# A change to a kernel

A Trainium2 kernel in raw Bass. Each change is traced through the code before it is run; then its result is given, and at the end why.

## The inputs

From the reference program:

~~~python
D_MODEL = 1024
BATCH = 1
SEQ = 256
DEPTH = 2
N_A_LAYERS = DEPTH // 2
N_B_LAYERS = DEPTH - N_A_LAYERS
DIFF_HEADS = 8
DIFF_SUB_DIM = D_MODEL // (2 * DIFF_HEADS)
DIFF_V_DIM = 2 * DIFF_SUB_DIM
SWA_Q_HEADS = 16
SWA_KV_HEADS = 2
SWA_HEAD_DIM = D_MODEL // SWA_Q_HEADS
SWA_GROUP = SWA_Q_HEADS // SWA_KV_HEADS
SWA_KV_WIDTH = SWA_KV_HEADS * SWA_HEAD_DIM
WINDOW = 128
BLOCK = 128
D_FF = 2816
ROPE_THETA = 500000.0
ROT_DIM = SWA_HEAD_DIM // 4
NORM_EPS = 1e-5
kernel_name = "yoco_diffattn_swa_sink_macaron"
_drawn_inputs = setup_inputs
def setup_inputs(seed: int = 0) -> dict:
    key = jax.random.key(seed)
    ks = iter(jax.random.split(key, 40))
    f32 = jnp.float32
    def dense(shape, fan_in):
        return jax.random.normal(next(ks), shape, f32) * (fan_in ** -0.5)
    def gain(shape):
        return 1.0 + 0.02 * jax.random.normal(next(ks), shape, f32)
    def small(shape, s):
        return s * jax.random.normal(next(ks), shape, f32)
    x = jax.random.normal(next(ks), (BATCH, SEQ, D_MODEL), f32)
    offsets = jax.random.randint(next(ks), (BATCH, 1), 0, 4096, dtype=jnp.int32)
    positions = jnp.arange(SEQ, dtype=jnp.int32)[None, :] + offsets
    return {
        "x": x,
        "positions": positions,
        "ln_ffn1": gain((DEPTH, D_MODEL)),
        "ffn1_w_gate": dense((DEPTH, D_MODEL, D_FF), D_MODEL),
        "ffn1_w_up": dense((DEPTH, D_MODEL, D_FF), D_MODEL),
        "ffn1_w_down": dense((DEPTH, D_FF, D_MODEL), D_FF),
        "ln_mix": gain((DEPTH, D_MODEL)),
        "ln_ffn2": gain((DEPTH, D_MODEL)),
        "ffn2_w_gate": dense((DEPTH, D_MODEL, D_FF), D_MODEL),
        "ffn2_w_up": dense((DEPTH, D_MODEL, D_FF), D_MODEL),
        "ffn2_w_down": dense((DEPTH, D_FF, D_MODEL), D_FF),
        "a_w_qkv": dense((N_A_LAYERS, D_MODEL, 3 * D_MODEL), D_MODEL),
        "a_w_o": dense((N_A_LAYERS, D_MODEL, D_MODEL), D_MODEL),
        "a_lambda_q1": small((N_A_LAYERS, DIFF_SUB_DIM), 0.1),
        "a_lambda_k1": small((N_A_LAYERS, DIFF_SUB_DIM), 0.1),
        "a_lambda_q2": small((N_A_LAYERS, DIFF_SUB_DIM), 0.1),
        "a_lambda_k2": small((N_A_LAYERS, DIFF_SUB_DIM), 0.1),
        "a_subln": gain((N_A_LAYERS, DIFF_V_DIM)),
        "b_w_q": dense((N_B_LAYERS, D_MODEL, D_MODEL), D_MODEL),
        "b_b_q": small((N_B_LAYERS, D_MODEL), 0.02),
        "b_sinks": small((N_B_LAYERS, SWA_Q_HEADS), 0.5),
        "b_w_o": dense((N_B_LAYERS, D_MODEL, D_MODEL), D_MODEL),
        "b_b_o": small((N_B_LAYERS, D_MODEL), 0.02),
        "kv_norm": gain((D_MODEL,)),
        "kv_w_k": dense((D_MODEL, SWA_KV_WIDTH), D_MODEL),
        "kv_b_k": small((SWA_KV_WIDTH,), 0.02),
        "kv_w_v": dense((D_MODEL, SWA_KV_WIDTH), D_MODEL),
        "kv_b_v": small((SWA_KV_WIDTH,), 0.02),
        "final_norm": gain((D_MODEL,)),
    }
def setup_inputs(seed=0):
    import zlib
    import numpy as np
    out = dict(_drawn_inputs(seed))
    spreads = {}
    factors = {'ln_ffn1': 4.238,
     'ln_ffn2': 6.343,
     'a_subln': 4.293,
     'b_b_q': 8.0,
     'b_sinks': 28.689,
     'b_b_o': 31.84,
     'kv_norm': 8.0,
     'kv_b_k': 59.708,
     'kv_b_v': 35.688,
     'final_norm': 7.506}
    for name, (base, spread) in spreads.items():
        noise = np.random.default_rng([zlib.crc32(name.encode()), seed]).standard_normal(out[name].shape)
        drawn = base * np.exp(spread * noise) if base else spread * noise
        out[name] = __import__('jax').numpy.asarray(drawn.astype(out[name].dtype))
    for name, factor in factors.items():
        out[name] = (out[name] * factor).astype(out[name].dtype)
    return out
~~~

## The kernel

This version passes the check below. Parts that the changes do not touch are left out, as marked.

~~~python
import math
from contextlib import ExitStack
import numpy as np
import concourse.bass as bass
from concourse import mybir
F32 = mybir.dt.float32
F32R = mybir.dt.float32r
BF16 = mybir.dt.bfloat16
I32 = mybir.dt.int32
ALU = mybir.AluOpType
ACT = mybir.ActivationFunctionType
AX = mybir.AxisListType
P = 128
D = 1024
# ... lines 15 to 17 left out
NPOS = SEQ // P
BANK = 512
# ... lines 20 to 29 left out
HEADS = 8
HD = 64
ROT = 16
KVW = 128
# ... lines 34 to 36 left out
SCALE = HD ** -0.5
MASKED = -3.0e38
U_FFN1_0 = 0
U_QKV = U_FFN1_0 + FFN_UNITS
# ... lines 41 to 50 left out
class Tally:
# ... lines 52 to 55 left out
    def next(self, key):
        self.n[key] = self.n.get(key, 0) + 1
        return self.last(key)
    def last(self, key):
        n = self.n.get(key, 0)
        if self.turn is not None and key in self.per_turn:
            return self.turn * self.per_turn[key] + n
        return n
    def enter(self, turn, per_turn):
        self.turn, self.per_turn, self.before = turn, per_turn, dict(self.n)
    def leave(self, turns):
        for key in set(self.n) | set(self.per_turn):
            grew = self.n.get(key, 0) - self.before.get(key, 0)
# ... lines 69 to 79 left out
def trunk(nc, a, out):
    with ExitStack() as ctx:
        def sb(name, shape, dt=F32):
            return ctx.enter_context(nc.sbuf_tensor(name, shape, dt))
        def sem(name):
            return ctx.enter_context(nc.semaphore(name))
# ... lines 86 to 90 left out
        with nc.sbuf_tensor("att_1", [P, FT * SEQ], F32) as att_1:
# ... lines 92 to 106 left out
        sinks = sb("sinks", [P, 2 * HEADS])
        negsink = sb("negsink", [P, 2 * HEADS])
# ... lines 109 to 113 left out
        inv_freq = sb("inv_freq", [P, ROT // 2])
        ang = sb("ang", [P, NPOS, ROT // 2])
        turns = sb("turns", [P, NPOS, ROT // 2])
        whole = sb("whole", [P, NPOS, ROT // 2])
        half_sin = sb("half_sin", [P, NPOS, ROT // 2])
        cos2 = sb("cos2", [P, NPOS, 2, ROT // 2])
# ... lines 120 to 126 stand in the diff
        ss_part = sb("ss_part", [P, 2])
# ... lines 128 to 134 stand in the diff
        sink_e = sb("sink_e", [P, NPOS, HEADS, 2])
        coef = sb("coef", [P, NPOS, HEADS])
        oss = sb("oss", [P, NPOS, HEADS])
        oms = sb("oms", [P, NPOS, HEADS])
        orstd = sb("orstd", [P, NPOS, HEADS])
        kvb = shared[:, 0:512].rearrange("p (t n) -> p t n", t=NPOS)
# ... lines 141 to 160 left out
        qT = att_2[:, 2 * D:4 * D].rearrange("p (k s) -> p k s", k=HEADS)
        kT_a = [f[:, 4 * D:5 * D].rearrange("p (k s) -> p k s", k=HEADS // 2) for f in (att_1, att_2)]
        pT = att_1[:, 0:2 * D].rearrange("p (r n) -> p r n", r=2)
        kv_xn = h[:, :, :].rearrange("p a n -> p (a n)")
        probs = [silu[:, :, :, :].rearrange("p a b n -> p (a b n)"),
                 h[:, :, :].rearrange("p a n -> p (a n)")]
        bank = [ctx.enter_context(nc.psum_tensor(f"bank{b}", [P, BANK], F32)) for b in range(8)]
# ... lines 168 to 181 left out
        s_filled = sem("s_filled")
        s_read = [sem(f"s_read{b}") for b in range(8)]
        s_ident = sem("s_ident")
        s_mask = sem("s_mask")
# ... lines 186 to 210 left out
        s_wo_half = sem("s_wo_half")
        s_unit_half = sem("s_unit_half")
        s_ss = sem("s_ss")
        s_rstd = sem("s_rstd")
        s_xn = sem("s_xn")
        s_dve = sem("s_dve")
# ... lines 217 to 222 stand in the diff
        s_scaled = sem("s_scaled")
        s_oss = sem("s_oss")
        s_orstd = sem("s_orstd")
        s_on = sem("s_on")
        s_bo = sem("s_bo")
        s_kdup = sem("s_kdup")
# ... lines 229 to 237 left out
        def own(pos):
            return slice(P * pos, P * (pos + 1))
        def per_bank(pos):
            return BANK // (P * (pos + 1))
        def rounds(pos):
            return HEADS // per_bank(pos)
        def pair(r):
            return (4, 5) if r % 2 == 0 else (6, 7)
# ... lines 246 to 251 stand in the diff
        MOVES = ["ln_mix_0", "ln_ffn2_0", "kv_norm", "ln_mix_1", "ln_ffn2_1"]
        FIRST_MOVES = ["ln_mix_0", "ln_mix_1", "ln_ffn2_1"]
        def move_no(name, pos):
            return (FIRST_MOVES if pos == 0 else MOVES).index("kv_norm" if name == "ln_ffn1_1" else name)
        SECOND_ORDER = ["ln_mix_0", "ln_ffn2_0", "ln_ffn1_1", "kv_norm", "ln_mix_1", "ln_ffn2_1"]
        def y_count(name, pos, j):
# ... lines 258 to 314 left out
        filled = {}
        FILLED_PER_TURN = 2
        taken = {}
        def in_sbuf(eng, key):
            b, n = taken[key]
            eng.wait_ge(s_read[b], n)
# ... lines 321 to 330 left out
        def _(pe):
            uses = [0] * 8
            count = [0]
            def take(b, turn=None):
                if turn is not None:
                    pe.wait_ge(s_read[b], turn + uses[b])
                elif uses[b]:
                    pe.wait_ge(s_read[b], uses[b])
                uses[b] += 1
            def fill(mm, key):
                mm.then_inc(s_filled, 1)
                count[0] += 1
                filled[key] = count[0]
# ... lines 344 to 440 left out
            def ffn(f, u0, name, next_name):
# ... lines 442 to 523 left out
                if next_name:
                    if f == 0:
                        pe.wait_ge(s_gain_rows, 16 * len(RAW))
                        take(6)
                        fill(nc.tensor.transpose(bank[6][:, 0:6 * KT], gain_rows, ident[0:6 * KT, 0:6 * KT]), ("gains",))
# ... lines 529 to 536 left out
            def kv_pass(pos):
# ... lines 538 to 544 left out
                for kt in range(KT):
                    cols = slice(w * kt, w * (kt + 1))
                    for i, (xs, ws) in enumerate(((hT_hi, hi), (hT_hi, lo), (hT_lo, hi))):
                        mm = nc.tensor.matmul(bank[b][:, 0:w], xs[:, kt, own(pos)], ws[:, cols],
                                              start=(kt == 0 and i == 0), stop=(kt == KT - 1 and i == 2))
                if pos == 0:
                    mm.then_inc(s_used, 1)
                else:
                    fill(mm, ("kv",))
            def scores(layer, pos, r):
# ... lines 555 to 575 stand in the diff
            def p_transposes(layer, pos, r):
                n, nk = per_bank(pos), pos + 1
                if layer == 0:
                    pe.wait_ge(s_mix, round_no(pos, r) + 1)
                    transposes(tiles(a_mix[:, r % 2, :], 0), pair(r)[1], ("pT", 0, pos, r, 1))
                    return
                view = probs[r % 2].rearrange("p (i c k q) -> p i c k q", i=n, c=2, k=nk)
                for c, b in enumerate(pair(r)):
                    pe.wait_ge(s_scaled, 2 * round_no(pos, r) + c + 1)
                    transposes([view[:, i, c, k, :] for i in range(n) for k in range(nk)], b,
                               ("pT", 1, pos, r, c))
            def values(pos, r):
                n, nk = per_bank(pos), pos + 1
                in_sbuf(pe, ("pT", 0, pos, r, 1))
                if r % (rounds(pos) // 2) == 0:
                    in_sbuf(pe, ("qkv", 2, 2 * r // rounds(pos), pos))
                for i in range(n):
                    head = n * r + i
                    j = head // 4
                    if head % 4 == 0:
                        take(acc(pos, j))
                    for k in range(nk):
                        mm = nc.tensor.matmul(bank[acc(pos, j)][:, KVW * (head % 4):KVW * (head % 4 + 1)],
                                              pT[:, r % 2, P * (nk * i + k):P * (nk * i + k + 1)],
                                              v_a[:, k, KVW * head:KVW * (head + 1)],
                                              start=(k == 0), stop=(k == nk - 1))
                    if head % 4 == 3:
                        fill(mm, ("o", 0, pos, j))
                        note(("o", 0, pos, j), acc(pos, j))
            def turned_values(pos, r):
                n, nk = per_bank(pos), pos + 1
                j, first_head = n * r // 4, n * r % 4
                b = o_bank(1, pos, j)
                for c in range(2):
                    in_sbuf(pe, ("pT", 1, pos, r, c))
                if first_head == 0:
                    take(b)
                for i in range(0, n, 2):
                    at = P * (first_head + i)
                    for k in range(nk):
                        for c in range(2):
                            p = pT[:, r % 2, BANK * c:BANK * (c + 1)].rearrange("p (i k q) -> p i k q", i=n, k=nk)
                            mm = nc.tensor.matmul(
                                bank[b][HD * c:HD * (c + 1), at:at + 2 * P].rearrange("p (i q) -> p i q", i=2),
                                kvb[:, k, KVW + HD * j:KVW + HD * (j + 1)], p[:, i:i + 2, k, :],
                                start=(k == 0), stop=(k == nk - 1), skip_group_check=True)
                if first_head + n == 4:
                    fill(mm, ("oT", 1, pos, j))
# ... lines 624 to 627 left out
            def projected(layer, u_wo, i, pos, part=None):
                def low_parts():
                    in_sbuf(pe, ("oT", layer, pos, i // 2))
# ... lines 631 to 634 left out
            def attend_0():
# ... lines 636 to 639 left out
                scores(0, 1, 2)
# ... lines 641 to 643 left out
                scores(0, 1, 3)
# ... lines 645 to 662 left out
            def attend_1():
# ... lines 664 to 666 left out
                in_sbuf(pe, ("qT_b", 1, 0))
                scores(1, 1, 0)
# ... lines 669 to 672 left out
                scores(1, 1, 1)
                p_transposes(1, 1, 0)
                wo(1, 0)
                scores(1, 1, 2)
                p_transposes(1, 1, 1)
                turned_values(1, 0)
                scores(1, 1, 3)
# ... lines 680 to 693 left out
            def warm(n):
                for _ in range(n):
                    nc.tensor.transpose(bank[3][:, 0:P], ident[:, :], ident[:, :])
# ... lines 697 to 699 left out
            fill(nc.tensor.transpose(bank[2][:, 0:KT], first_rows, ident[0:KT, 0:KT]), ("first",))
# ... lines 701 to 714 left out
            def qk_ready(pos):
                for which in range(2):
                    for j in range(2):
                        in_sbuf(pe, ("qkT", which, pos, j))
            for part in range(3):
                u0 = U_QKV + 4 * part
                for pos in range(NPOS):
                    for i in range(4):
# ... lines 723 to 729 left out
                        if (part, pos, i) == (1, 0, 3):
                            qk_transposes(0, 0)
                        if (part, pos, i) == (1, 1, 0):
                            qk_transposes(0, 1)
                        if part < 2:
                            continue
# ... lines 736 to 742 stand in the diff
                        if (pos, i) == (0, 2):
                            qk_transposes(1, 1)
                        if (pos, i) == (1, 0):
                            p_transposes(0, 0, 0)
                        if (pos, i) == (1, 1):
                            values(0, 0)
                            p_transposes(0, 0, 1)
                            qk_ready(1)
                            scores(0, 1, 0)
                        if (pos, i) == (1, 2):
                            values(0, 1)
                            scores(0, 1, 1)
# ... lines 755 to 758 left out
            for pos in range(NPOS):
                for i in range(4):
# ... lines 761 to 773 left out
                    if (pos, i) == (1, 0):
                        in_sbuf(pe, ("kT",))
                        in_sbuf(pe, ("qT_b", 0, 0))
                        q_transposes(0, 1, 6)
                        scores(1, 0, 0)
                    if (pos, i) == (1, 1):
                        in_sbuf(pe, ("qT_b", 0, 1))
                        scores(1, 0, 1)
# ... lines 782 to 786 left out
        def _(sp):
            def load(u, parts, turn=None):
# ... lines 789 to 791 left out
                for i, (dst, src) in enumerate(parts):
# ... lines 793 to 827 left out
            def ffn(f, u0, name, w_gate, w_up, w_down, l, *vectors):
                gate = w_gate[l].rearrange("(k p) f -> p k f", p=P)
                up = w_up[l].rearrange("(k p) f -> p k f", p=P)
                def unit(u, half, col, turn=None):
                    dst = raw[:, slot(u), :].rearrange("p (k g c) -> p k g c", k=4, g=2)
                    load(u, [(dst[:, :, i, :], w[:, 4 * half:4 * half + 4, bass.ds(col, CH)])
                             for i, w in enumerate((gate, up))], turn)
# ... lines 835 to 913 left out
            def vector(name):
                src = {"b_b_q": a["b_b_q"][0:1], "b_b_o": a["b_b_o"][0:1], "final_norm": a["final_norm"].unsqueeze(0)}[name]
# ... lines 916 to 918 left out
                sp.dma_start(vec[:, n, :], src.to_broadcast([P, D])).then_inc(s_vec[n], 16)
            def load_x(pos, j):
                cols = slice(BANK * j, BANK * (j + 1))
# ... lines 922 to 928 left out
            load(U_KV, [(dst[:, :, i, :], a[w].rearrange("(k p) n -> p k n", p=P))
                        for i, w in enumerate(("kv_w_k", "kv_w_v"))])
# ... lines 931 to 940 left out
        def _(pool):
            t = Tally()
            def link(ins):
                ins.then_inc(s_pool, 1)
                pool.wait_ge(s_pool, t.next("pool"))
            link(nc.gpsimd.memset(ident[:, :], 0.0))
            nc.gpsimd.affine_select(out=ident[:, :], in_=ident[:, :], compare_op=ALU.not_equal, fill=1.0,
                                    base=0, pattern=[[-1, P]], channel_multiplier=1).then_inc(s_ident, 1)
            nc.gpsimd.memset(mhalf[:, :], -0.5).then_inc(s_ident, 1)
            pool.wait_ge(s_ident, 2)
            def norm_scale(pos):
                pool.wait_ge(s_ss, t.next("ss"))
                link(nc.gpsimd.tensor_scalar(ms[:, pos:pos + 1], ss[:, pos:pos + 1], 1.0 / D, EPS,
                                             ALU.mult, ALU.add))
                nc.gpsimd.tensor_tensor(rstd[:, pos:pos + 1], ms[:, pos:pos + 1], mhalf[:, 0:1],
# ... lines 956 to 965 stand in the diff
            nc.gpsimd.affine_select(out=mask_b[:, 0, :], in_=mask_b[:, 0, :], compare_op=ALU.is_gt, fill=MASKED,
                                    base=0, pattern=[[1, P]], channel_multiplier=-1).then_inc(s_mask, 1)
            for i in range(ROT // 2):
                freq = float(np.float32(THETA ** (-2.0 * i / ROT)))
                nc.gpsimd.memset(inv_freq[:, i:i + 1], freq).then_inc(s_pool, 1)
                t.next("pool")
            pool.wait_ge(s_last_hT[1], 16 * H_READS)
            for pos in range(NPOS):
                pool.dma_start(pos_i[:, pos:pos + 1], a["positions"][0, own(pos)].unsqueeze(1)).then_inc(s_pos, 16)
            for i, name in enumerate(("a_lambda_q1", "a_lambda_k1", "a_lambda_q2", "a_lambda_k2")):
                pool.dma_start(lams[:, i, :], a[name][0:1].to_broadcast([P, HD])).then_inc(s_small, 16)
            pool.dma_start(gsub[:, :], a["a_subln"][0:1].to_broadcast([P, KVW])).then_inc(s_small, 16)
            pool.dma_start(sinks[:, :], a["b_sinks"][0:1].to_broadcast([P, 2 * HEADS])).then_inc(s_small, 16)
            for i, name in enumerate(("kv_b_k", "kv_b_v")):
                pool.dma_start(bkv[:, KVW * i:KVW * (i + 1)],
                               a[name].unsqueeze(0).to_broadcast([P, KVW])).then_inc(s_small, 16)
            for i, name in enumerate(RAW):
# ... lines 983 to 987 left out
            link(nc.gpsimd.tensor_copy(pos_f[:, :], pos_i[:, :]))
            for pos in range(NPOS):
                link(nc.gpsimd.tensor_scalar(ang[:, pos, :], inv_freq[:, :], pos_f[:, pos:pos + 1], None, ALU.mult))
            NEAREST = 1.5 * 2.0 ** 23
            for unit in (4096.0, 1.0):
                link(nc.gpsimd.tensor_scalar(turns[:, :, :], ang[:, :, :], 1.0 / (2 * math.pi * unit), NEAREST,
                                             ALU.mult, ALU.add))
                link(nc.gpsimd.tensor_scalar(turns[:, :, :], turns[:, :, :], -NEAREST, None, ALU.add))
                for part in split_2pi():
                    link(nc.gpsimd.tensor_scalar(whole[:, :, :], turns[:, :, :], part * unit, None, ALU.mult))
                    link(nc.gpsimd.tensor_tensor(ang[:, :, :], ang[:, :, :], whole[:, :, :], ALU.subtract))
# ... lines 999 to 1002 left out
            link(nc.gpsimd.tensor_tensor(lamp, pairs[:, :, 0, :], pairs[:, :, 1, :], ALU.mult))
            w = HD // 2
            while w:
                dst = lamd[:, :].unsqueeze(2) if w == 1 else lamp[:, :, 0:w]
                ins = nc.gpsimd.tensor_tensor(dst, lamp[:, :, 0:w], lamp[:, :, w:2 * w], ALU.add)
                if w > 1:
                    link(ins)
                w //= 2
            ins.then_inc(s_lamd, 1)
            nc.gpsimd.tensor_scalar(gsub[:, :], gsub[:, :], 1.0 - LAMBDA_INIT, None, ALU.mult).then_inc(s_table, 1)
            nc.gpsimd.tensor_scalar(negsink[:, :], sinks[:, :], -1.0, None, ALU.mult).then_inc(s_table, 1)
            pool.wait_ge(s_trig, 2)
            link(nc.gpsimd.tensor_tensor(turns[:, :, :], half_sin[:, :, :], half_sin[:, :, :], ALU.mult))
            link(nc.gpsimd.tensor_scalar(cos2[:, :, 0, :], turns[:, :, :], -2.0, 1.0, ALU.mult, ALU.add))
            nc.gpsimd.tensor_copy(cos2[:, :, 1, :], cos2[:, :, 0, :]).then_inc(s_table, 1)
            nc.gpsimd.tensor_scalar(sin2[:, :, 0, :], sin2[:, :, 1, :], -1.0, None, ALU.mult).then_inc(s_table, 1)
            pool.wait_ge(s_lame, 1)
            link(nc.gpsimd.tensor_tensor(neglam[:, :], lame[:, 1:2], lame[:, 0:1], ALU.subtract))
            nc.gpsimd.tensor_scalar(neglam[:, :], neglam[:, :], -LAMBDA_INIT, None, ALU.add).then_inc(s_table, 1)
            def rope(view, n, pos):
                half = ROT // 2
                c = cos2[:, pos, :, :].rearrange("p a b -> p (a b)").unsqueeze(1).to_broadcast([P, n, ROT])
                straight, crossed = rot[:, 0, 0:n, :], rot[:, 1, 0:n, :]
                if t.last("rope"):
                    pool.wait_ge(s_rope, t.last("rope"))
                nc.gpsimd.tensor_tensor(straight, view[:, :, 0:ROT], c, ALU.mult).then_inc(s_pool, 1)
                t.next("pool")
                for i in range(2):
                    nc.gpsimd.tensor_tensor(crossed[:, :, half * i:half * (i + 1)],
                                            view[:, :, half * (1 - i):half * (2 - i)],
                                            sin2[:, pos, i:i + 1, :].to_broadcast([P, n, half]),
                                            ALU.mult).then_inc(s_pool, 1)
                    t.next("pool")
                pool.wait_ge(s_pool, t.last("pool"))
                return nc.gpsimd.tensor_tensor(view[:, :, 0:ROT], straight, crossed, ALU.add)
# ... lines 1038 to 1040 left out
            for which, view in enumerate((q_a, k_a)):
                for pos in range(NPOS):
                    for j in range(2):
                        in_sbuf(pool, ("qkv", which, j, pos))
                        cols = slice(BANK * j, BANK * (j + 1))
                        rope(view[:, pos, cols].rearrange("p (g d) -> p g d", d=HD), HEADS, pos).then_inc(s_rope, 1)
                        t.next("rope")
            def sub_norm_scale(pos, j):
                heads = slice(4 * j, 4 * j + 4)
                pool.wait_ge(s_oss, half_no(pos, j))
                link(nc.gpsimd.tensor_scalar(oms[:, pos, heads], oss[:, pos, heads], 1.0 / (2 * HD), EPS,
                                             ALU.mult, ALU.add))
                nc.gpsimd.tensor_tensor(orstd[:, pos, heads], oms[:, pos, heads], mhalf[:, 0:4],
# ... lines 1054 to 1061 left out
            for pos in range(NPOS):
                in_sbuf(pool, ("kv", pos))
                keys = kvb[:, pos, 0:KVW].rearrange("p (g d) -> p g d", d=HD)
                link(rope(keys, 2, pos))
                for e in range(2):
                    ins = nc.gpsimd.tensor_copy(kdup[:, pos, :, e, :], keys)
                ins.then_inc(s_kdup, 1)
            norm_scale(0)
            norm_scale(1)
            for pos in range(NPOS):
                for j in range(2):
                    in_sbuf(pool, ("q_b", j, pos))
                    cols = slice(BANK * j, BANK * (j + 1))
                    rope(xn[:, pos, cols].rearrange("p (g d) -> p g d", d=HD), HEADS, pos).then_inc(s_rope, 1)
# ... lines 1076 to 1082 left out
        def _(act):
# ... lines 1084 to 1097 left out
            def junk_free():
                for key, done in (("ss", s_ss), ("oss", s_oss)):
                    if t.last(key):
                        act.wait_ge(done, t.last(key))
# ... lines 1102 to 1120 left out
            def landed_hi(name, pos, j):
                act.wait_ge(s_x_landed[pos][j], 16 * H_READS * (move_no(name, pos) + 1))
                for kt in range(4 * j, 4 * j + 4):
                    nc.scalar.activation(squares(x_parts(name)[0], pos, kt), landed_tile(pos, kt), ACT.Copy,
                                         scale=gain_column(name, kt)).then_inc(s_land_hi[pos], 1)
            def ffn(f, u0, name, aside=None):
                def silu_gate(pos, j, g, turn=None):
                    if pos == 0:
                        n = filled["gu", f, g, j]
                        act.wait_ge(s_filled, n if turn is None else turn * FILLED_PER_TURN + n)
# ... lines 1131 to 1133 left out
                    nc.scalar.activation(silu_of(pos, j, g), bank[acc(pos, j)][:, 0:CH], ACT.Silu,
                                         scale=rstd[:, pos:pos + 1]).then_inc(s_silu, 1)
# ... lines 1136 to 1201 left out
            def boundary(key, u0, name):
                square(0, key)
                split(u0)
                if name == "ln_mix_0":
                    in_sbuf(act, ("gains",))
# ... lines 1207 to 1210 left out
                split(u0 + 3)
                square(1, key)
            def copy_bank(dst, b, sem_full, n, scale=1.0):
                act.wait_ge(sem_full, n)
                return nc.scalar.activation(dst, bank[b][:, :], ACT.Copy, scale=scale)
            def transposed(dst, b, key):
# ... lines 1217 to 1236 stand in the diff
                    transposed(pT[:, r % 2, at:at + BANK], pair(r)[c], ("pT", layer, pos, r, c))
            def first_split(kt):
                part = [kt0 <= kt < kt1 for kt0, kt1 in FIRST_PARTS].index(True)
                act.wait_ge(first_full(part), 32)
                nc.scalar.activation(tile_of(w_hi, kt), tile_of(raw, kt), ACT.Copy
                                     ).then_inc(s_hi if kt % 4 == 3 else s_part_hi, 1)
            def first_hi(pos, j):
                in_sbuf(act, ("xT", "ln_ffn1_0", pos, j))
# ... lines 1245 to 1263 left out
            def tables():
                act.wait_ge(s_fold, 1)
                nc.scalar.activation(half_sin[:, :, :], ang[:, :, :], ACT.Sin, scale=0.5).then_inc(s_trig, 1)
                nc.scalar.activation(sin2[:, :, 1, :], ang[:, :, :], ACT.Sin).then_inc(s_trig, 1)
                act.wait_ge(s_lamd, 1)
                nc.scalar.activation(lame[:, :], lamd[:, :], ACT.Exp).then_inc(s_lame, 1)
            ffn(0, U_FFN1_0, "ln_ffn1_0", tables)
            boundary(("down", 0), U_QKV, "ln_mix_0")
            def projection(part, pos, j, dst):
                if part == 0:
                    act.wait_ge(s_rstd, rstd_count("ln_mix_0", pos))
                scale = rstd[:, pos:pos + 1]
                if pos == 0:
                    ins = copy_bank(dst, acc(0, j), s_filled, filled["qkv", part, j], scale)
                else:
                    ins = copy_bank(dst, acc(1, j), s_used, U_QKV + 4 * part + 2 * j + 2, scale)
                ins.then_inc(s_read[acc(pos, j)], 1)
# ... lines 1281 to 1317 left out
            def o_squares(pos, j):
                in_sbuf(act, ("o", 0, pos, j))
                junk_free()
                t.next("oss")
                for head in range(4 * j, 4 * j + 4):
                    ins = nc.scalar.activation(junk[:, KVW * head:KVW * (head + 1)],
                                               xn[:, pos, KVW * head:KVW * (head + 1)], ACT.Square,
                                               accum_out=oss[:, pos, head:head + 1])
                ins.then_inc(s_oss, 1)
            def o_hi(layer, pos, j):
                act.wait_ge(s_filled, filled["oT", layer, pos, j])
# ... lines 1329 to 1405 left out
            act.wait_ge(s_ss, t.last("ss"))
# ... lines 1407 to 1413 left out
            nc.scalar.activation(xn[:, 1, 0:BANK], xn[:, 1, 0:BANK], ACT.Copy, scale=rstd[:, 1:2]).then_inc(s_last, 1)
# ... lines 1415 to 1417 left out
        def _(dve):
            t = Tally()
            def link(ins):
                ins.then_inc(s_dve, 1)
                dve.wait_ge(s_dve, t.next("dve"))
# ... lines 1423 to 1434 left out
            def x_gained(name, key, last=True):
                for j, b in enumerate(x_banks(0)):
                    dve.wait_ge(s_filled, filled[("xT", *key, j)])
                    nc.vector.tensor_tensor(y_of(name, j).rearrange("p (t s) -> p t s", t=4),
                                            bank[b][:, :].rearrange("p (t s) -> p t s", t=4),
                                            gain_of(name, j).unsqueeze(2).to_broadcast([P, 4, P]),
                                            ALU.mult).then_inc(s_read[b] if last else s_y, 1)
# ... lines 1442 to 1447 left out
            def landed_lo(name, pos):
                hi, lo = x_parts(name)
                for kt in range(KT):
                    dve.wait_ge(s_land_hi[pos], hi_count(name, pos, kt))
                    ins = nc.vector.scalar_tensor_tensor(out=squares(lo, pos, kt), in0=landed_tile(pos, kt),
# ... lines 1453 to 1455 left out
                    if kt % 4 == 3:
                        ins.then_inc(s_y_lo[pos], 1)
            def residual_turned(key, pos, scale, u_last, u_between=None):
                if pos == 0:
                    dve.wait_ge(s_filled, filled[key])
                else:
                    dve.wait_ge(s_used, u_last + 1)
                for j in range(2):
                    cols = slice(BANK * j, BANK * (j + 1))
                    nc.vector.scalar_tensor_tensor(out=x[:, pos, cols], in0=bank[acc(pos, j)][:, :], scalar=scale,
                                                   in1=x[:, pos, cols], op0=ALU.mult,
                                                   op1=ALU.add).then_inc(s_read[acc(pos, j)], 1)
                    in_sbuf(dve, (*key, pos, j))
                    if pos == 0 and key == ("wo", 1):
                        dve.wait_ge(s_filled, filled["pT", 1, 1, 2 + j, 1])
# ... lines 1471 to 1475 left out
            def residual(key, pos, scale, u_last):
                if pos == 0:
                    dve.wait_ge(s_filled, filled[key])
                else:
                    dve.wait_ge(s_used, u_last + 1)
                for j in range(2):
                    cols = slice(BANK * j, BANK * (j + 1))
                    nc.vector.scalar_tensor_tensor(out=x[:, pos, cols], in0=bank[acc(pos, j)][:, :], scalar=scale,
                                                   in1=x[:, pos, cols], op0=ALU.mult,
                                                   op1=ALU.add).then_inc(s_read[acc(pos, j)], 1)
            def boundary(key, u_last, u0, name, scale=0.5):
                residual_turned(key, 0, scale, u_last)
                if name == "ln_mix_0":
                    dve.wait_ge(s_filled, filled["gains",])
                    nc.vector.tensor_copy(gains[:, :], bank[6][:, 0:6 * KT]).then_inc(s_read[6], 1)
# ... lines 1491 to 1500 left out
            def add_bias(dst, pos, b, w, bias):
                nc.vector.scalar_tensor_tensor(out=dst, in0=bank[b][:, 0:w], scalar=rstd[:, pos:pos + 1], in1=bias,
                                               op0=ALU.mult, op1=ALU.add).then_inc(s_read[b], 1)
            def ffn(f, u0, name):
                def mul(pos, j, g=0):
                    dve.wait_ge(s_silu, t.next("silu"))
                    b = acc(pos, j)
                    nc.vector.scalar_tensor_tensor(out=h[:, pos, CH * j:CH * (j + 1)], in0=bank[b][:, CH:2 * CH],
                                                   scalar=rstd[:, pos:pos + 1], in1=silu_of(pos, j, g),
                                                   op0=ALU.mult, op1=ALU.mult).then_inc(s_read[b], 1)
                def h_turned(pos, g, turn=0):
                    b, n = taken["gu", f, g, 1, pos]
                    dve.wait_ge(s_read[b], n + turn)
# ... lines 1514 to 1516 left out
                def h_lo(pos, g, turn=0):
                    dve.wait_ge(s_hipart, t.next("hipart"))
# ... lines 1519 to 1523 left out
                def h_last_turned(pos):
                    b, n = taken["gu", f, H_BLOCKS, 0, pos]
                    dve.wait_ge(s_read[b], n)
# ... lines 1527 to 1529 left out
                def h_last_lo(pos):
                    dve.wait_ge(s_hipart, t.next("hipart"))
# ... lines 1532 to 1535 left out
                def turn_of(g, turn=None):
# ... lines 1537 to 1549 left out
                    if g == 0 and name == "ln_ffn1_1":
                        dve.wait_ge(s_filled, filled["kv",])
# ... lines 1552 to 1590 left out
                split(u0 + 26)
                h_lo(1, 4)
                for i in range(27, 30):
                    split(u0 + i)
                h_last_lo(0)
                h_last_lo(1)
                for i in range(30, 33):
# ... lines 1598 to 1622 stand in the diff
                                                    op0=ALU.mult, op1=ALU.mult))
                p = probs[r % 2].rearrange("p (i c k) -> p i c k", i=n, c=2)
                for i in range(n):
                    head = n * r + i
                    ins = nc.vector.scalar_tensor_tensor(out=a_mix[:, r % 2, keys * i:keys * (i + 1)],
                                                         in0=p[:, i, 1, :], scalar=coef[:, pos, head:head + 1],
                                                         in1=p[:, i, 0, :], op0=ALU.mult, op1=ALU.add)
                ins.then_inc(s_mix, 1)
# ... lines 1631 to 1643 stand in the diff
            def output(pos, j):
                heads, b = slice(4 * j, 4 * j + 4), acc(pos, j)
                dve.wait_ge(s_filled, filled["o", 0, pos, j])
                w, r = 2 * HD, rden[:, pos, heads, 0]
                n = BANK // w
                nc.vector.tensor_tensor(
                    xn[:, pos, BANK * j:BANK * (j + 1)].rearrange("p (n d) -> p n d", n=n),
                    bank[b][:, :].rearrange("p (n d) -> p n d", n=n),
                    r.unsqueeze(2).to_broadcast([P, n, w]), ALU.mult).then_inc(s_read[b], 1)
            def sub_norm(pos, j):
                dve.wait_ge(s_orstd, half_no(pos, j))
                for head in range(4 * j, 4 * j + 4):
                    o = xn[:, pos, KVW * head:KVW * (head + 1)]
                    ins = nc.vector.scalar_tensor_tensor(out=o, in0=o, scalar=orstd[:, pos, head:head + 1],
                                                         in1=gsub[:, :], op0=ALU.mult, op1=ALU.mult)
                ins.then_inc(s_on, 1)
            def o_lo(layer, pos, j):
                b = o_bank(layer, pos, j)
                dve.wait_ge(s_o_hi, o_count(layer, pos, j))
                nc.vector.tensor_tensor(xT_lo[:, 4 * j:4 * j + 4, own(pos)],
                                        bank[b][:, :].rearrange("p (k s) -> p k s", k=4),
                                        xT_hi[:, 4 * j:4 * j + 4, own(pos)].bitcast(F32),
                                        ALU.subtract).then_inc(s_read[b], 1)
# ... lines 1667 to 1691 left out
            def first_gained(pos, j):
                b = x_banks(pos)[j]
                dve.wait_ge(s_filled, filled["xT", "ln_ffn1_0", pos, j])
                nc.vector.tensor_tensor(xn[:, pos, BANK * j:BANK * (j + 1)].rearrange("p (k s) -> p k s", k=4),
                                        bank[b][:, :].rearrange("p (k s) -> p k s", k=4),
                                        first[:, 4 * j:4 * j + 4].unsqueeze(2).to_broadcast([P, 4, P]),
                                        ALU.mult).then_inc(s_read[b], 1)
            def first_lo(pos, j):
                dve.wait_ge(s_hipart, t.next("hipart"))
                tile = slice(4 * j, 4 * j + 4)
# ... lines 1702 to 1712 left out
            dve.wait_ge(s_filled, filled["first",])
            nc.vector.tensor_copy(first, bank[2][:, 0:KT]).then_inc(s_first, 1)
# ... lines 1715 to 1769 left out
            x_gained("kv_norm", ("down", 1), last=False)
# ... lines 1771 to 1785 left out
            def queries(pos, j):
                cols = slice(BANK * j, BANK * (j + 1))
                if pos == 0:
                    dve.wait_ge(s_filled, filled["q_b", j])
                else:
                    dve.wait_ge(s_used, U_WQ + 2 * j + 2)
# ... lines 1792 to 1798 stand in the diff
                                        ALU.add).then_inc(s_earg, 1)
            def biased(pos):
                vo, n = vec_of("b_b_o")
                dve.wait_ge(s_vec[vo], n)
                nc.vector.tensor_tensor(x[:, pos, :], x[:, pos, :], vec[:, vo, :], ALU.add).then_inc(s_bo, 1)
            def heads_maxima(pos, r):
                maxima(1, pos, r)
# ... lines 1806 to 1838 left out
            nc.vector.scalar_tensor_tensor(out=xn[:, 0, :], in0=x[:, 0, :], scalar=rstd[:, 0:1], in1=vec[:, v, :],
                                           op0=ALU.mult, op1=ALU.mult).then_inc(s_xn, 1)
            for j in range(2):
                cols = slice(BANK * j, BANK * (j + 1))
                if j == 0:
                    dve.wait_ge(s_filled, filled["down", 3, 0])
                else:
                    dve.wait_ge(s_used, N_UNITS)
                nc.vector.scalar_tensor_tensor(out=x[:, 1, cols], in0=bank[acc(1, j)][:, :], scalar=0.5,
                                               in1=x[:, 1, cols], op0=ALU.mult, op1=ALU.add).then_inc(s_res, 1)
                if j == 0:
                    dve.wait_ge(s_res, 1)
                    nc.vector.tensor_tensor(xn[:, 1, cols], x[:, 1, cols], vec[:, v, cols],
                                            ALU.mult).then_inc(s_last_gained, 1)
            dve.wait_ge(s_part_ss, 2)
            nc.vector.tensor_scalar(ms[:, 1:2], ss_part[:, 0:1], ss_part[:, 1:2], EPS, ALU.add,
                                    ALU.add).then_inc(s_part_ss, 1)
            dve.wait_ge(s_rstd, rstd_count("final_norm", 1))
            nc.vector.scalar_tensor_tensor(out=xn[:, 1, BANK:D], in0=x[:, 1, BANK:D], scalar=rstd[:, 1:2],
                                           in1=vec[:, v, BANK:D], op0=ALU.mult, op1=ALU.mult).then_inc(s_xn, 1)
# ... lines 1859 to 1875 left out
~~~

## The check

Each version is built for the chip and then run in the instruction-level simulator with its race detector on. The run must end, and the outputs must be finite and agree with the reference within bounds. A version can fail by a data race, a semaphore race, a deadlock, NaN or inf, wrong values, a read of memory that it has not written, or a refusal by the build. The simulator fills memory that was never written with NaN and refuses most reads of bytes that still belong to an earlier tile. The race detector takes semaphore waits and drains, with what follows from them, as order. Queue order serves between TensorE's matmuls and transposes, except in the row-tile case below; on another engine it does not order a compute instruction's write after an earlier compute instruction's read, whatever the distance. It also counts as data races, when nothing orders them, two engines on one PSUM bank and 32-partition quadrant, reads included; two matmuls from different row tiles of one tiling mode into one bank and quadrant; and two Pool instructions in which different Q7 cores both read or both write the same 16 partitions, the cores being counted from each operand's start partition. A wait on an engine's compute instruction covers its earlier compute instructions. Most reads of SBUF or PSUM bytes last written under another tensor's name are refused, padding included.

## Change 1, to the kernel above

~~~diff
--- before.py
+++ after.py
@@ -120,7 +120,6 @@
         sin2 = sb("sin2", [P, NPOS, 2, ROT // 2])
         rot = sb("rot", [P, 2, 2 * HEADS, ROT])
         ident = sb("ident", [P, P])
-        identb = sb("identb", [P, P], BF16)
         mask_a = sb("mask_a", [P, 2, P], BF16)
         mask_b = sb("mask_b", [P, 2, P], BF16)
         ss = sb("ss", [P, NPOS])
@@ -128,7 +127,6 @@
         ms = sb("ms", [P, NPOS])
         rstd = sb("rstd", [P, NPOS])
         mhalf = sb("mhalf", [P, HEADS])
-        mx = sb("mx", [P, NPOS, HEADS, 2])
         negm = sb("negm", [P, NPOS, HEADS, 2])
         den = sb("den", [P, NPOS, HEADS, 2])
         rden = sb("rden", [P, NPOS, HEADS, 2])
@@ -217,6 +215,7 @@
         s_pool = sem("s_pool")
         s_rope = sem("s_rope")
         s_negm = sem("s_negm")
+        s_exp = sem("s_exp")
         s_mix = sem("s_mix")
         s_earg = sem("s_earg")
         s_esink = sem("s_esink")
@@ -246,6 +245,12 @@
         def round_no(pos, r):
             return r + pos * rounds(0)
         ROUNDS = rounds(0) + rounds(1)
+        def negm_count(layer, pos, r, c, i):
+            alone = per_bank(pos) - 1
+            before = 20 * layer + 12 * pos + 2 * alone * r
+            return before + alone * c + i + 1
+        def exp_count(layer, pos, r, c):
+            return 2 * (ROUNDS * layer + round_no(pos, r)) + c + 1
         NORMS = ["ln_ffn1_0", "ln_mix_0", "ln_ffn2_0", "kv_norm", "ln_ffn1_1", "ln_mix_1", "ln_ffn2_1",
                  "final_norm"]
         RAW = ["ln_mix_0", "ln_ffn2_0", "kv_norm", "ln_ffn1_1", "ln_mix_1", "ln_ffn2_1"]
@@ -555,21 +560,15 @@
                 if layer == 1 and pos == 1 and r == 2:
                     in_sbuf(pe, ("qT_b", 1, 1))
                 n, keys = per_bank(pos), P * (pos + 1)
-                mask = mask_a if layer == 0 else mask_b
-                first_block = 1 if layer == 0 else 1 - pos
-                masked = P * (2 - first_block)
-                mask = mask[:, first_block:2, :].rearrange("p b k -> p (b k)").unsqueeze(1).to_broadcast([P, n, masked])
                 for b in pair(r):
                     take(b)
-                    nc.tensor.matmul(bank[b][:, :].rearrange("p (n k) -> p n k", n=n)[:, :, keys - masked:keys],
-                                     identb[:, :], mask, start=True, stop=False, skip_group_check=True)
                 for i in range(n):
                     head = n * r + i
                     for c, b in enumerate(pair(r)):
                         rows = slice(HD * c, HD * (c + 1))
                         kT = kT_a[head // 4][rows, head % 4, 0:keys] if layer == 0 else kT_b[rows, head // 4, 0:keys]
                         mm = nc.tensor.matmul(bank[b][:, keys * i:keys * (i + 1)], qT[rows, head, own(pos)], kT,
-                                              start=False, stop=(i == n - 1), skip_group_check=True)
+                                              start=(i == 0), stop=(i == n - 1), skip_group_check=True)
                         if i == n - 1:
                             fill(mm, ("scores", layer, pos, r, c))
                             note(("scores", layer, pos, r, c), b)
@@ -736,7 +735,6 @@
                         if (pos, i) == (0, 0):
                             qk_transposes(1, 0)
                         if (pos, i) == (0, 1):
-                            pe.wait_ge(s_mask, 4)
                             qk_ready(0)
                             scores(0, 0, 0)
                             scores(0, 0, 1)
@@ -956,10 +954,8 @@
                                         ALU.pow).then_inc(s_rstd, 1)
             norm_scale(0)
             norm_scale(1)
-            for m in (identb[:, :], mask_a[:, :, :], mask_b[:, :, :]):
+            for m in (mask_a[:, :, :], mask_b[:, :, :]):
                 link(nc.gpsimd.memset(m, 0.0))
-            nc.gpsimd.affine_select(out=identb[:, :], in_=identb[:, :], compare_op=ALU.not_equal, fill=1.0,
-                                    base=0, pattern=[[-1, P]], channel_multiplier=1).then_inc(s_mask, 1)
             for m in (mask_a, mask_b):
                 nc.gpsimd.affine_select(out=m[:, 1, :], in_=m[:, 1, :], compare_op=ALU.is_ge, fill=MASKED,
                                         base=0, pattern=[[-1, P]], channel_multiplier=1).then_inc(s_mask, 1)
@@ -1217,20 +1213,23 @@
                 copy_bank(dst, b, s_filled, filled[key]).then_inc(s_read[b], 1)
             def exps(layer, pos, r):
                 sinks_of = slice(per_bank(pos) * r, per_bank(pos) * (r + 1))
-                act.wait_ge(s_negm, ROUNDS * layer + round_no(pos, r) + 1)
                 n, keys = per_bank(pos), P * (pos + 1)
                 p = probs[r % 2].rearrange("p (i c k) -> p i c k", i=n, c=2)
-                for c, b in enumerate(pair(r)):
+                for c in range(2):
                     for i in range(n):
                         head = n * r + i
                         if layer == 1 and (c, i) == (1, 0):
                             act.wait_ge(s_earg, round_no(pos, r) + 1)
                             e = sink_e[:, pos, sinks_of, :]
                             nc.scalar.activation(e, e, ACT.Exp).then_inc(s_esink, 1)
-                        ins = nc.scalar.activation(p[:, i, c, :], bank[b][:, keys * i:keys * (i + 1)], ACT.Exp,
-                                                   bias=negm[:, pos, head, c:c + 1], scale=SCALE,
+                        if i < n - 1:
+                            act.wait_ge(s_negm, negm_count(layer, pos, r, c, i))
+                        else:
+                            in_sbuf(act, ("scores", layer, pos, r, c))
+                        ins = nc.scalar.activation(p[:, i, c, :], p[:, i, c, :], ACT.Exp,
+                                                   bias=negm[:, pos, head, c:c + 1], scale=-1.0,
                                                    accum_out=den[:, pos, head, c:c + 1])
-                    ins.then_inc(s_read[b], 1)
+                    ins.then_inc(s_exp, 1)
             def p_transposed(layer, pos, r):
                 for c in (1,) if layer == 0 else (0, 1):
                     at = 0 if layer == 0 else BANK * c
@@ -1598,25 +1597,26 @@
                     split(u0 + i)
             def maxima(layer, pos, r):
                 n, keys = per_bank(pos), P * (pos + 1)
-                heads = slice(n * r, n * (r + 1))
+                mask = (mask_a, mask_b)[layer][:, 1 - pos:2, :].rearrange("p b k -> p (b k)")
+                if (layer, pos, r) == (0, 0, 0):
+                    dve.wait_ge(s_mask, 3)
+                p = probs[r % 2].rearrange("p (i c k) -> p i c k", i=n, c=2)
+                if layer == 1 and r >= 2:
+                    dve.wait_ge(s_filled, filled["pT", layer, pos, r - 2, 1])
+                elif layer == 1 and pos == 1:
+                    dve.wait_ge(s_filled, filled["pT", layer, 0, r, 1])
                 for c, b in enumerate(pair(r)):
                     dve.wait_ge(s_filled, filled["scores", layer, pos, r, c])
-                    nc.vector.tensor_reduce(mx[:, pos, heads, c], bank[b][:, :].rearrange("p (i k) -> p i k", i=n),
-                                            AX.X, ALU.max).then_inc(s_dve, 1)
-                    t.next("dve")
-                dve.wait_ge(s_dve, t.last("dve"))
-                if layer == 0:
-                    ins = nc.vector.tensor_scalar(negm[:, pos, heads, :], mx[:, pos, heads, :], -SCALE, None, ALU.mult)
-                else:
-                    sink = negsink[:, :].rearrange("p (h c) -> p h c", c=2)
-                    ins = nc.vector.scalar_tensor_tensor(out=negm[:, pos, heads, :], in0=mx[:, pos, heads, :],
-                                                         scalar=-SCALE, in1=sink[:, heads, :],
-                                                         op0=ALU.mult, op1=ALU.min)
-                ins.then_inc(s_negm, 1)
+                    for i in range(n):
+                        head = n * r + i
+                        least = -MASKED if layer == 0 else negsink[:, 2 * head + c:2 * head + c + 1]
+                        ins = nc.vector.tensor_tensor_reduce(p[:, i, c, :], bank[b][:, keys * i:keys * (i + 1)], mask,
+                                                             -SCALE, least, ALU.add, ALU.min, negm[:, pos, head, c:c + 1])
+                        ins.then_inc(s_negm if i < n - 1 else s_read[b], 1)
             def combine(pos, r):
                 n, keys = per_bank(pos), P * (pos + 1)
                 heads = slice(n * r, n * (r + 1))
-                in_sbuf(dve, ("scores", 0, pos, r, 1))
+                dve.wait_ge(s_exp, exp_count(0, pos, r, 1))
                 link(nc.vector.reciprocal(rden[:, pos, heads, :], den[:, pos, heads, :]))
                 link(nc.vector.scalar_tensor_tensor(out=coef[:, pos, heads], in0=den[:, pos, heads, 0],
                                                     scalar=neglam[:, 0:1], in1=rden[:, pos, heads, 1],
@@ -1631,13 +1631,13 @@
             def scaled(pos, r):
                 n, keys = per_bank(pos), P * (pos + 1)
                 heads = slice(n * r, n * (r + 1))
+                p = probs[r % 2].rearrange("p (i c k) -> p i c k", i=n, c=2)
                 dve.wait_ge(s_esink, round_no(pos, r) + 1)
-                in_sbuf(dve, ("scores", 1, pos, r, 1))
-                link(nc.vector.tensor_tensor(den[:, pos, heads, :], den[:, pos, heads, :],
-                                             sink_e[:, pos, heads, :], ALU.add))
-                link(nc.vector.reciprocal(rden[:, pos, heads, :], den[:, pos, heads, :]))
-                p = probs[r % 2].rearrange("p (i c k) -> p i c k", i=n, c=2)
                 for c in range(2):
+                    dve.wait_ge(s_exp, exp_count(1, pos, r, c))
+                    link(nc.vector.tensor_tensor(den[:, pos, heads, c], den[:, pos, heads, c],
+                                                 sink_e[:, pos, heads, c], ALU.add))
+                    link(nc.vector.reciprocal(rden[:, pos, heads, c], den[:, pos, heads, c]))
                     nc.vector.tensor_tensor(p[:, :, c, :], p[:, :, c, :],
                                             rden[:, pos, heads, c].unsqueeze(2).to_broadcast([P, n, keys]),
                                             ALU.mult).then_inc(s_scaled, 1)
@@ -1792,7 +1792,7 @@
                 dve.wait_ge(s_rstd, rstd_count("ln_mix_1", pos))
                 add_bias(xn[:, pos, cols], pos, acc(pos, j), BANK, vec[:, v, cols])
             def sink_minus_max(pos, r):
-                dve.wait_ge(s_negm, ROUNDS + round_no(pos, r) + 1)
+                in_sbuf(dve, ("scores", 1, pos, r, 1))
                 heads = slice(per_bank(pos) * r, per_bank(pos) * (r + 1))
                 nc.vector.tensor_tensor(sink_e[:, pos, heads, :], negm[:, pos, heads, :],
                                         sinks[:, :].rearrange("p (h c) -> p h c", c=2)[:, heads, :],
~~~

### Trace

**1. The diff in order.**
- `identb` and `mx` go; semaphore `s_exp` is added.
- New helpers are `negm_count` and `exp_count`.
- PE `scores`: the mask matmul goes, and `start=(i == 0)` arrives. The wait `s_mask, 4` goes.
- Pool: the `identb` memset and select go.
- ACT `exps`: reads `p` in SBUF in place, with new waits, and increments `s_exp`.
- DVE `maxima`: one `tensor_tensor_reduce` per head into `p` and `negm`. It increments `s_negm` or `s_read[b]`.
- DVE `combine`, `scaled` and `sink_minus_max` have changed waits.

**2. PSUM start flags.** At pos 0, n=4 and keys=128; at pos 1, n=2 and keys=256. Do the heads after the first add onto stale data? `start=(i == 0)` clears the bits of the whole 2 KiB bank over the written quadrants, per the Trainium skill's PSUM page. Heads i=1..3 then find clear bits on disjoint columns and overwrite. The c=0 and c=1 matmuls come from different row tiles but go to different banks, (4,5) or (6,7). All 512 columns are written.

**3. Arithmetic.** The reduce gives `p = (score + mask) * -SCALE`, and `negm` is the minimum of those values and `least`.
- Layer 0: `least` is 3e38, so `negm` is minus the scaled maximum.
- Layer 1: `least` is `-sink`, so `negm` is min(-max, -sink), as the removed code computed.
- The activation is exp(-p + negm), which equals exp(SCALE*s - max). A masked element is p = 3.75e37, finite, and gives exp = 0.
- SCALE is 1/8, so the stored product loses nothing.

**4. Mask slices.** `[:, 1 - pos:2, :]` is 128 columns at pos 0 and 256 at pos 1, matching `keys`. In layer 0 at pos 1 it includes `mask_a[:, 0, :]`, which was not used before. It holds the memset zero from `link(nc.gpsimd.memset(m, 0.0))`, and no select touches it. `mask_b` block 0 is used at pos 1 as before.

**5. `s_mask`.** The increments left are `mask_a` block 1, `mask_b` block 1 and `mask_b` block 0, which is 3. DVE waits for 3 before its first mask read, which covers the linked memsets. The removed PE wait guarded only operands PE no longer reads. Pool reaches these instructions right after the first norms, so no cycle forms.

**6. `negm_count`.** Per round the alone-counted heads are 2·3=6 at pos 0 and 2·1=2 at pos 1. A layer totals 2·6+4·2=20.
- First, (0,0,0,0,0): 1.
- Middle, (0,1,2,1,0): 12+4+1+0+1=18. By hand: 12, rounds 0 and 1 give 4, and c=0 gives 1, so the next is 18.
- Last, (1,1,3,1,0): 20+12+6+1+1=40.
The order of calls is that of the old `ROUNDS * layer + round_no`. The last head of each c is awaited through `s_read[b]`, which that head itself increments.

**7. `s_read` ownership.** Each score use of a bank still gets one increment, now from DVE. PE `take(b)` waits for `uses[b]`, so increment n+1 cannot precede n even though ACT makes the pT ones. ACT no longer touches the score bank, so a pT transpose after the DVE read meets no reader.

**8. `exp_count`.** Two increments per round: (0,0,0,0) is 1, and (1,1,3,1) is 2·11+2=24. That equals two per round over 12 rounds. `combine` waits for c=1, which covers c=0. `scaled` waits per c.

**9. DVE now writes `p`: write after read in layer 0.** Does `maxima(0, 1, 0)` overwrite `probs[0]` while `combine(0, 0)`, also on DVE, still counts as reading it? DVE queue order gives nothing. `combine` ends with `s_mix`; PE `p_transposes(0,0,0)` waits `s_mix >= 1` and is printed before `scores(0, 1, 0)`. Its fill is awaited by `dve.wait_ge(s_filled, ...)`. Round (0,1,1) writes `probs[1]`, behind `p_transposes(0,0,1)`, also printed earlier. For rounds (0,1,2) and (0,1,3) the transposes of two rounds back stand in omitted lines.

**10. The same in layer 1.** PE reads `probs` directly in `p_transposes`. New waits cover it: at pos 1, r=0 and r=1 wait for `pT` of (0,r); r=2 and r=3 wait for `pT` of (1,r-2). Do they deadlock? `p_transposes(1, 1, 0)` is printed before `scores(1, 1, 2)`, and (1,1,1) before (1,1,3), so the wait adds nothing to what the score fill already needs. For r=0 and r=1 the transposes lie in omitted lines.

**11. First rounds of each layer.** `probs` overlays `silu` and `h`. DVE's own reads of `silu` in `mul` increment `s_read[b]`, which later PE takes wait on before the score fills. Any other reader of those names lies in unprinted lines.

**12. ACT in place.** ACT reads `p[:, i, c, :]` after the DVE write, by `s_negm` or `s_read`. DVE meanwhile writes other heads' elements. In `scaled`, c=0 runs while ACT may write c=1 in `p` and `den`. The strided sets are disjoint. The passing kernel already had PE reading c=0 tiles while DVE scaled c=1.

**13. `negm`, `sink_e`, `den`.** `sink_minus_max` waits for `("scores", 1, pos, r, 1)`, DVE's final reduce of the round, covering every `negm` of it. ACT's sink exponential still waits `s_earg`, and `scaled` waits `s_esink`. Layer 1 rewrites `negm` after the layer 0 `combine` calls waited on ACT's readers. No cycle: the c=0 exponentials need nothing from `s_earg`.

**14. Legality.** The reduce has one PSUM input (fp32), one SBUF input (bf16 mask), an fp32 SBUF output, a number (layer 0) or a `[P,1]` fp32 scalar (layer 1), and a `[P,1]` accumulator. One PSUM tensor input is allowed, and pointer scalars do not count. The exact builder signature is not shown; the Trainium skill does not say. SBUF use falls, and one semaphore is added.

**15. Weighing.** No printed line yields a fault. The riskiest new access is DVE's write of `probs[r % 2]` over its own earlier reads. It is closed by `pe.wait_ge(s_mix, round_no(pos, r) + 1)` ahead of the score fill in layer 0, and by the added `filled["pT", ...]` waits in layer 1. What remains is the unprinted call order and the acceptance of `tensor_tensor_reduce`. The forecast is a pass.

Verdict before the run: it passes the check (chance of passing: 79 in 100).

### Result

The version passed the check. It also gave the right result on a Trainium2 chip.

## Why change 1 passed

A near version failed with a data race:

~~~text
PsumBankConflict: PSUM bank conflict (core 0): Activation READ(bank4) and the earlier DVE WRITE(bank4) both use PSUM bank 4, partitions 0-31, and nothing orders them: the earlier instruction is DVE instruction #140 and engine Activation is only synchronized with DVE instructions through #135.
[cut]
~~~

From that version to this one (the hunks that bear on the fault; 4 others are left out):

~~~diff
--- before.py
+++ after.py
@@ -1211,5 +1216,5 @@
                 n, keys = per_bank(pos), P * (pos + 1)
                 p = probs[r % 2].rearrange("p (i c k) -> p i c k", i=n, c=2)
-                for c, b in enumerate(pair(r)):
+                for c in range(2):
                     for i in range(n):
                         head = n * r + i
@@ -1218,9 +1223,12 @@
                             e = sink_e[:, pos, sinks_of, :]
                             nc.scalar.activation(e, e, ACT.Exp).then_inc(s_esink, 1)
-                        act.wait_ge(s_negm, negm_count(layer, pos, r, c, i))
-                        ins = nc.scalar.activation(p[:, i, c, :], bank[b][:, keys * i:keys * (i + 1)], ACT.Exp,
+                        if i < n - 1:
+                            act.wait_ge(s_negm, negm_count(layer, pos, r, c, i))
+                        else:
+                            in_sbuf(act, ("scores", layer, pos, r, c))
+                        ins = nc.scalar.activation(p[:, i, c, :], p[:, i, c, :], ACT.Exp,
                                                    bias=negm[:, pos, head, c:c + 1], scale=-1.0,
                                                    accum_out=den[:, pos, head, c:c + 1])
-                    ins.then_inc(s_read[b], 1)
+                    ins.then_inc(s_exp, 1)
             def p_transposed(layer, pos, r):
                 for c in (1,) if layer == 0 else (0, 1):
@@ -1593,16 +1601,21 @@
                 if (layer, pos, r) == (0, 0, 0):
                     dve.wait_ge(s_mask, 3)
+                p = probs[r % 2].rearrange("p (i c k) -> p i c k", i=n, c=2)
+                if layer == 1 and r >= 2:
+                    dve.wait_ge(s_filled, filled["pT", layer, pos, r - 2, 1])
+                elif layer == 1 and pos == 1:
+                    dve.wait_ge(s_filled, filled["pT", layer, 0, r, 1])
                 for c, b in enumerate(pair(r)):
                     dve.wait_ge(s_filled, filled["scores", layer, pos, r, c])
                     for i in range(n):
                         head = n * r + i
-                        s = bank[b][:, keys * i:keys * (i + 1)]
                         least = -MASKED if layer == 0 else negsink[:, 2 * head + c:2 * head + c + 1]
-                        nc.vector.tensor_tensor_reduce(s, s, mask, -SCALE, least, ALU.add, ALU.min,
-                                                       negm[:, pos, head, c:c + 1]).then_inc(s_negm, 1)
+                        ins = nc.vector.tensor_tensor_reduce(p[:, i, c, :], bank[b][:, keys * i:keys * (i + 1)], mask,
+                                                             -SCALE, least, ALU.add, ALU.min, negm[:, pos, head, c:c + 1])
+                        ins.then_inc(s_negm if i < n - 1 else s_read[b], 1)
             def combine(pos, r):
                 n, keys = per_bank(pos), P * (pos + 1)
                 heads = slice(n * r, n * (r + 1))
-                in_sbuf(dve, ("scores", 0, pos, r, 1))
+                dve.wait_ge(s_exp, exp_count(0, pos, r, 1))
                 link(nc.vector.reciprocal(rden[:, pos, heads, :], den[:, pos, heads, :]))
                 link(nc.vector.scalar_tensor_tensor(out=coef[:, pos, heads], in0=den[:, pos, heads, 0],
~~~

The easiest place to break is the overlap inside one score bank. `exps` starts head i after `act.wait_ge(s_negm, negm_count(layer, pos, r, c, i))`, while DVE may already be on the next head, which lies in the same bank.

In the near version, `tensor_tensor_reduce(s, s, mask, ...)` wrote its result back to the bank, and ACT read `bank[b][:, keys * i:keys * (i + 1)]`. Waiting for one head's `s_negm` did not order ACT against DVE's write of a later head. The message shows this: Activation READ of bank 4 against DVE #140, with synchronization only through #135. Disjoint columns do not help, since the PSUM page and the checker both forbid two engines on one bank and quadrant unordered.

Here DVE writes `p[:, i, c, :]` in SBUF, and ACT's `activation(p[:, i, c, :], p[:, i, c, :], ...)` never reads the scores from PSUM. The early start is then harmless, because the heads are disjoint SBUF elements. The bank has only DVE as its score reader, and `s_read[b]` comes from the last head. PE's `take(b)` waits for that before pT transposes refill the bank, and ACT copies them out only after `s_filled`. The added `filled["pT", ...]` waits keep DVE's new writes behind PE's reads of `probs` in layer 1.

The trace in hindsight. The forecast was right. Steps 6, 7 and 12 carry it: the counts recompute to 18 and 40, `s_read[b]` comes from DVE's last head, and ACT works on SBUF. The trace never named the ACT and DVE overlap within a bank as the main risk; it ranked the reuse of `probs` first.

Step 7 is false in "ACT no longer touches the score bank": `transposed(pT[...], pair(r)[c], ...)` still copies from those banks. ACT only stopped reading the scores there, and `s_filled` orders the copies.

Steps 9, 10 and 11 rested partly on left-out lines. Step 14's "fp32 SBUF output" did too, as the types of `silu` and `h` are not printed. The result settles that the build accepts `tensor_tensor_reduce` in this form, and that the checker finds the unprinted order sufficient.

To carry over. When a per-head semaphore lets a second engine start before the first has finished a PSUM bank, check that the second engine's operand is not in that bank and quadrant. Disjoint columns do not separate them; moving the handed-over data to SBUF does, provided its reuse is also ordered.
